# A change to a kernel

A Trainium2 kernel in raw Bass. Each change is traced through the code before it is run; then its result is given, and at the end why.

## The inputs

From the reference program:

~~~python
D_MODEL = 1024
BATCH = 1
SEQ = 512
DEPTH = 1
CHUNK = 64
SB_BLOCK = 128
SB_HEADS = 8
SB_HEAD_DIM = 64
SB_WIDTH = SB_HEADS * SB_HEAD_DIM
RET_HEADS = 8
RET_QK_DIM = 64
RET_V_DIM = 128
RET_QK_WIDTH = RET_HEADS * RET_QK_DIM
RET_V_WIDTH = RET_HEADS * RET_V_DIM
IN_COLS = 3 * SB_WIDTH + 2 * RET_QK_WIDTH + 2 * RET_V_WIDTH
N_BRANCHES = 2
ROPE_BASE = 10000.0
N_GROUPS = 4
EXPERTS_PER_GROUP = 4
N_EXPERTS = N_GROUPS * EXPERTS_PER_GROUP
TOP_K_IN_GROUP = 2
D_FF_EXPERT = 512
EPS = 1e-6
HEAD_DIM = 64
MIX_WIDTH = D_MODEL
N_HEADS_A = (MIX_WIDTH // 2) // HEAD_DIM
N_HEADS_B = (MIX_WIDTH // 2) // HEAD_DIM
D_NOPE = HEAD_DIM
D_ROPE = HEAD_DIM // 2
KV_RANK = 2 * HEAD_DIM
V_DIM = HEAD_DIM
IDX_HEADS = 8
IDX_DIM = HEAD_DIM
TOPK_MAX = 256
Q_BLOCK = 128
DILATED_PATTERNS = ((128, 1), (512, 4), (2048, 16))
CROSS_HEADS = 4
CROSS_HEAD_DIM = D_MODEL // CROSS_HEADS
MEM_TOKENS = 256
D_FF = 4 * D_MODEL
ROPE_THETA = 10000.0
NORM_EPS = 1e-6
_drawn_inputs = setup_inputs
def setup_inputs(seed=0):
    out = dict(first_inputs(seed))
    for name, value in second_inputs(seed + 1).items():
        if name != "x":
            out[name + "_2"] = value
    return out
def setup_inputs(seed=0):
    import zlib
    import numpy as np
    out = dict(_drawn_inputs(seed))
    spreads = {}
    factors = {'b_gate': 3.686,
     'ret_norm_g': 3.066,
     'b_group_router': 3.861,
     'b_expert_router': 4.508,
     'norm_mix_g_2': 3.004,
     'kv_norm_g_2': 8.0,
     'norm_cross_g_2': 8.0,
     'norm_mem_g_2': 8.0,
     'norm_mlp_g_2': 9.664,
     'norm_final_g_2': 7.425}
    for name, (base, spread) in spreads.items():
        noise = np.random.default_rng([zlib.crc32(name.encode()), seed]).standard_normal(out[name].shape)
        drawn = base * np.exp(spread * noise) if base else spread * noise
        out[name] = __import__('jax').numpy.asarray(drawn.astype(out[name].dtype))
    for name, factor in factors.items():
        out[name] = (out[name] * factor).astype(out[name].dtype)
    return out
~~~

## The kernel

This version passes the check below. Parts that the changes do not touch are left out, as marked.

~~~python
import numpy as np
import concourse.bass as bass
from concourse import mybir
F32 = mybir.dt.float32
FR = mybir.dt.float32r
I32 = mybir.dt.int32
U32 = mybir.dt.uint32
ACT = mybir.ActivationFunctionType
ALU = mybir.AluOpType
AX = mybir.AxisListType
P = 128
D = 1024
S = 512
KT = D // P
TB = S // P
# ... lines 16 to 18 left out
NG, NE = 4, 16
NR = NG + NE
FF = 512
# ... lines 22 to 28 left out
CHUNK_COLS = 2048
RING = 2
MOE_RING = 12
MOE_AHEAD = 6
MOE_HI = 4
PAIRS = NE // 2
# ... lines 35 to 40 stand in the diff
                  ("cross", KT), ("mem", KT), ("mlp", KT), ("final", KT), ("eps", 1)]:
    COLS[_name] = _at
    _at += _n
N_COLS = _at
# ... lines 45 to 60 left out
def build(nc, d):
    BASE = 16512
    def at(name, kb, shape, dt=F32):
        return nc.alloc_sbuf_tensor_at(name, shape, dt, offset=BASE + int(kb * 1024))
    def sem(name):
        return nc.alloc_semaphore(name)
# ... lines 67 to 74 left out
    ident = at("ident", 128, [P, P])
# ... lines 76 to 78 left out
    before = at("before", 130, [P, P])
# ... lines 80 to 86 left out
    psum = nc.alloc_psum_tensor("psum", [P, 8, 512], F32)
# ... lines 88 to 94 left out
    def load_chunk(sp, c, i=0):
# ... lines 96 to 100 left out
    def split_hi(act, c, tiles_before, i=0, ti=0):
# ... lines 102 to 106 left out
        act.activation(w_hi[c % RING][:, :], raw[c % RING][:, :], ACT.Copy).then_inc(hi_ready, 1)
    def split_lo(pool, c, i=0):
# ... lines 109 to 111 left out
        pool.tensor_tensor(w_lo[c % RING][:, :], raw[c % RING][:, :], w_hi[c % RING][:, :].bitcast(F32),
                           ALU.subtract).then_inc(lo_ready, 1)
# ... lines 114 to 124 left out
    def dense_sync(sp, name, after=None):
# ... lines 126 to 133 left out
    def dense_pool(pool, name, after=None, halves_first=False, splits=2):
# ... lines 135 to 177 left out
    def three_pass(pe, out, lh, ll, rh, rl, first, last, **more):
        pe.matmul(out, lh, rh, start=first, stop=False, **more)
        pe.matmul(out, lh, rl, start=False, stop=False, **more)
        return pe.matmul(out, ll, rh, start=False, stop=last, **more)
# ... lines 182 to 186 left out
    def dense_pe(pe, name, ah, al, n_tok=S, kts=KT, hooks=None,
# ... lines 188 to 190 left out
        def body(i):
            for b in range(k):
                slot = (c0 + b) % RING
# ... lines 194 to 201 left out
                for m, kt in steps:
                    j = per * b + m
                    bank = (t0 + j) % 4
# ... lines 205 to 223 left out
    def dense_rows(pe, name, ah, al, hooks=None, norm=None):
        c0, t0 = FIRST_CHUNK[name], FIRST_TILE[name]
        for b in range(2):
            slot = (c0 + b) % RING
            wh, wl = (w[slot][:, :].rearrange("p (k n) -> p k n", n=S) for w in (w_hi, w_lo))
            pe.wait_ge(lo_ready, c0 + b + 1)
            for m in range(TB):
                bank = (t0 + m) % 4
# ... lines 232 to 246 left out
    class Norm:
# ... lines 248 to 268 left out
        def wait_split(self, eng, n=KT):
# ... lines 270 to 318 left out
        def vector_split(self, dve, ready=None, between=None):
# ... lines 320 to 323 left out
            def low(kt):
# ... lines 325 to 354 left out
    def link(dve, ins):
        steps["dve"] += 1
        ins.then_inc(dve_step, 1)
        dve.wait_ge(dve_step, steps["dve"])
# ... lines 359 to 457 left out
        for kt in range(4):
            x_low(kt)
        first_low(1, hi_ready, lo_ready)
        for kt in range(4, KT):
            x_low(kt)
        for kt in range(1, 5):
            norm1.add_square(dve, kt)
        split_lo(dve, 1)
        for kt in range(5, KT):
# ... lines 467 to 500 left out
        for kt in range(4):
# ... lines 502 to 504 left out
        for kt in range(4, KT):
            x_high(kt)
        for kt in range(5):
            norm1.square(act, kt)
        split_hi(act, 1, 0)
        for kt in range(5, KT):
# ... lines 511 to 513 left out
        for kt in range(3):
            norm_high(kt)
        split_hi(act, 3, 4)
        for kt in range(3, KT):
# ... lines 518 to 537 left out
    Z = [flat[:, 1536 * b:1536 * b + SPAN] for b in range(2)]
# ... lines 539 to 565 left out
    def sticks_tensor(pe):
# ... lines 567 to 580 left out
        def scores(h):
# ... lines 582 to 597 left out
            firsts = Z[h % 2][:, S:S + 2 * 3 * P].rearrange("p (b n) -> p b n", b=2)[:, :, 0:P]
            pe.matmul(firsts, ident_r[:, :], hide_r[:, :, :], start=False, stop=True, skip_group_check=True)
            o = SEG[2 * P]
            pe.matmul(Z[h % 2][:, o:o + P], ident_r[:, :], hide_r[:, 0, :], start=False, stop=True,
                      skip_group_check=True).then_inc(z_done, 1)
        def logs(h):
# ... lines 604 to 606 left out
            for part, ready, sums, summed in ((l_hi, l_high, s_hi, s_high), (l_lo, l_low, s_lo, s_low)):
                pe.wait_ge(ready, h + 1)
                for j in range(TB):
                    o, n = span(j)
                    pe.matmul(Z[h % 2][:, o:o + n], tri_r[:, :], part[:, o:o + n], start=False, stop=True,
                              skip_group_check=True)
                pe.wait_ge(summed, h + 1)
                for j in range(TB - 1):
                    o, n = span(j + 1)
                    mm = pe.matmul(last(j, n)[:, 0:P], minus_r[:, :], part[:, o:o + P], start=False, stop=True,
                                   skip_group_check=True)
                pe.matmul(last(1, P), minus_r[:, :], sums[:, 0:P], start=False, stop=True, skip_group_check=True)
                mm = pe.matmul(last(0, 2 * P), minus_r[:, :], sums[:, P:3 * P], start=False, stop=True,
                               skip_group_check=True)
# ... lines 621 to 651 left out
    def sticks_vector(dve):
# ... lines 653 to 681 left out
        def low(p):
# ... lines 683 to 709 left out
    def sticks_scalar(act):
# ... lines 711 to 725 left out
        def high(p):
# ... lines 727 to 792 left out
        def move(self, sp, name, out, q, heads=4):
# ... lines 794 to 819 left out
    def gate_scalar(act):
        for name in ("ret_q", "ret_k"):
            dense_act(act, name)
        dense_act(act, "gate_sb", lambda e, i, j, bank: e.activation(
            gate[:, bass.ds(4 * i + j, 1), :], psum[:, bank:bank + 1, :], ACT.Sigmoid,
            bias=cols[:, bass.ds(4 * i + j + COLS["bgate"], 1)]).then_inc(bank_free, 1))
# ... lines 826 to 918 left out
    def retention_vector(dve):
        def decayed(h):
# ... lines 921 to 924 left out
            for j in range(TB):
                o, n = span(j)
                ins = dve.tensor_tensor(prod[h % 3][:, o:o + n], pair_scores(h, o, n), dec[DECAY_AT[h]][:, 0:n], ALU.mult)
# ... lines 928 to 939 left out
    def retention_scalar(act):
        norm_mem.warm_up(act)
        for h in range(HEADS + 1):
            if h < HEADS:
                act.wait_ge(rv_done, h + 1)
                act.activation(ret_y[:, h, :], psum[:, 5 + h % 3, :], ACT.Copy).then_inc(rc_done, 1)
# ... lines 946 to 948 left out
            if h >= 1:
                act.wait_ge(rm_done, h)
                act.activation(ret_rms[h - 1][:, :], psum[:, 5 + (h - 1) % 3, :], ACT.Sqrt, scale=1.0 / RV,
                               bias=col("eps")).then_inc(rr_done, 1)
# ... lines 953 to 955 left out
    g_mul, g_hi, g_lo, m_add, m_hi, m_lo = (
        sem("mix_" + n) for n in ("gated", "gated_high", "gated_low", "sum", "high", "low"))
# ... lines 958 to 988 left out
    def mix_scalar(act):
        t0, c0 = FIRST_TILE["ret_g"], FIRST_CHUNK["ret_g"]
        def high(t):
            act.wait_ge(g_mul, t + 1)
            act.activation(y_hi[:, t, :], g_tmp[t % 4][:, :], ACT.Copy).then_inc(g_hi, 1)
        act.wait_ge(bank_free, t0 + 4)
        for t in range(KT):
# ... lines 996 to 998 left out
            act.activation(g_tmp[t % 4][:, :], psum[:, (t0 + t) % 4, :], ACT.Silu).then_inc(bank_free, 1)
# ... lines 1000 to 1005 left out
        dense_act(act, "gate_ret", lambda e, i, j, bank: e.activation(
            gate2[:, bass.ds(4 * i + j, 1), :], psum[:, bank:bank + 1, :], ACT.Sigmoid,
            bias=cols[:, bass.ds(4 * i + j + COLS["bgate"] + KT, 1)]).then_inc(bank_free, 1))
        norm_mem.act_root(act)
        t0, c0 = FIRST_TILE["ret_out"], FIRST_CHUNK["ret_out"]
        for t in range(KT):
            act.wait_ge(m_add, t + 1)
            act.activation(x_hi[:, t, :], mix[:, t, :], ACT.Copy).then_inc(m_hi, 1)
# ... lines 1014 to 1016 left out
        residual_act(act, "out", norm2, root=False, gained=lambda t: act.activation(
            hn[:, t, :], res[:, t, :], ACT.Copy, scale=col("ffn", t)).then_inc(hn_ready, 1), square_first=True)
    def mix_vector(dve):
# ... lines 1020 to 1037 left out
        def mix_low(t):
            dve.wait_ge(m_hi, t + 1)
            dve.tensor_tensor(x_lo[:, t, :], mix[:, t, :], x_hi[:, t, :].bitcast(F32), ALU.subtract).then_inc(m_lo, 1)
        for t in range(KT):
# ... lines 1042 to 1047 left out
            dve.tensor_tensor(mix[:, t, :], mix[:, t, :], m_tmp[t % 4][:, :], ALU.add).then_inc(m_add, 1)
# ... lines 1049 to 1053 left out
        dve.tensor_reduce(four_sums[:, :], ident[:, :].rearrange("p (g n) -> p n g", n=NR_WIDE), AX.X, ALU.add)
        add_residual(dve, "out", norm2, invert=False)
    def mix_tensor(pe):
        dense_pe(pe, "ret_g", x_hi, x_lo)
        dense_pe(pe, "gate_ret", x_hi, x_lo)
        pe.wait_ge(rr_done, HEADS)
# ... lines 1060 to 1074 stand in the diff
    def small(name, shape, dt=F32):
# ... lines 1076 to 1082 stand in the diff
    lg, gmax, gdif, gexp, gsum, pg = (small(n, [P, TB] + s) for n, s in (
        ("logits", [NR]), ("gmax", []), ("gdif", [NG]), ("gexp", [NG]), ("gsum", []), ("pgroup", [])))
    geq, gord, gtop, goh, gpen = (small(n, [P, TB] + s) for n, s in (
        ("geq", [NG]), ("gord", [NG]), ("gtop", []), ("gone", [NG]), ("gpen", [NG])))
    ml, eeq, eord, etop = (small(n, [P, TB] + s) for n, s in (("masked", [NE]), ("eeq", [NE]), ("eord", [NE]), ("etop", [])))
    best = small("best", [P, 2, TB])
    eoh = small("eone", [P, 2, TB, NE])
    both = small("both", [P, TB, NE])
# ... lines 1091 to 1101 stand in the diff
        hot_done, lists_done = (sem("route_" + n) for n in (
            "in", "logits", "transposed", "rows_read", "rows_stored", "gdif", "gexp", "edif", "eexp", "both", "ranks",
            "one_hot", "lists"))
    RAW_KB = (48, 56, 64, 72, 188, 196, 16, 24, 32, 40, 80, 88)
    HI_KB = (144, 152, 96, 104)
    ring = [at(f"moe_w{s}", RAW_KB[s], [P, CHUNK_COLS]) for s in range(MOE_RING)]
    ring_lo = [at(f"moe_lo{s}", RAW_KB[s], [P, CHUNK_COLS], FR) for s in range(MOE_RING)]
    ring_hi = [at(f"moe_hi{s}", HI_KB[s], [P, CHUNK_COLS], FR) for s in range(MOE_HI)]
    xg = [at(f"moe_x{b}", 176 + 4 * b, [P, D]) for b in range(2)]
    moe_landed = [sem(f"moe_landed{s}") for s in range(MOE_RING // 2)]
    xg_landed = [sem(f"moe_x_landed{b}") for b in range(2)]
    col_done, wait_seen, tokens_ready = sem("moe_column"), sem("moe_wait_seen"), sem("route_tokens")
    def gather(pool, n, b):
        columns = 2 * n + b + 3 if isinstance(n, int) else 4 * (n - 2) + 2 * b + 8
        pool.tensor_copy(token_col[b][:, :], list_tokens[:, bass.ds(2 * n + b, 1)]).then_inc(col_done, 1)
        pool.wait_ge(col_done, columns)
        pool.sem_inc(wait_seen, 1)
        pool.indirect_dma_start(
            out=xg[b][:, :], out_offset=None, in_=hn_rows,
            in_offset=bass.IndirectOffsetOnAxis(ap=token_col[b][:, :].bitcast(U32), axis=0),
            bounds_check=S - 1, oob_is_err=False)\
            .then_inc(xg_landed[b], 16)
    def wide(ap, shape, axis):
        return ap.unsqueeze(axis).to_broadcast(shape)
# ... lines 1126 to 1144 stand in the diff
            if b == 1:
                pe.wait_ge(tr_ev[half], 2 * n + 1)
            for k in range(4):
                mm = pe.transpose(psum[:, 6 + half, k * P:(k + 1) * P],
                                  xg[b][:, (4 * half + k) * P:(4 * half + k + 1) * P], ident[:, :])
            mm.then_inc(tr[half], 1)
    def moe_split_chunk(act, n, s):
        act.wait_ge(moe_landed[s // 2], 32 * n + 32)
        act.wait_ge(moe_used, MOE_RING * n + MOE_RING - MOE_HI + s + 1)
        act.activation(ring_hi[s % MOE_HI][:, :], ring[s][:, :], ACT.Copy).then_inc(moe_high, 1)
# ... lines 1155 to 1162 stand in the diff
                          ALU.subtract).then_inc(moe_low, 1)
# ... lines 1164 to 1172 stand in the diff
        for c in range(MOE_AHEAD):
            if c == 4:
                sp.wait_ge(lg_done, 1)
# ... lines 1176 to 1178 left out
            sp.dma_start(ring[c][:, :], d["w_moe_ahead"][PAIRS - 1, c]).then_inc(moe_landed[c // 2], 16)
    rounds_read = []
    def route_tensor(pe):
# ... lines 1182 to 1209 left out
        def ranks_of_tokens():
            pe.wait_ge(both_done, 1)
            flat_both = both[:, :, :].rearrange("p q e -> p (q e)")
            pe.matmul(psum[:, 6, 0:TB * NE], before[:, :], flat_both, start=True, stop=False, skip_group_check=True)
            for q in range(1, TB + 1):
                mm = pe.matmul(psum[:, 6, q * NE:(TB + 1) * NE], ones[:, :], flat_both[:, 0:(TB + 1 - q) * NE], start=False,
                               stop=(q == TB), skip_group_check=True)
            mm.then_inc(rank_done, 1)
# ... lines 1218 to 1224 stand in the diff
        pe.sem_inc(moe_used, MOE_RING)
        pe.wait_ge(r_in, 96)
        logits()
# ... lines 1228 to 1235 left out
    def route_scalar(act):
# ... lines 1237 to 1250 left out
        def evacuate(t):
            act.wait_ge(tile_done, t0 + t + 1)
            act.activation(kc_out[:, t, :], psum[:, (t0 + t) % 4, 0:MEM], ACT.Copy).then_inc(bank_free, 1)
        act.wait_ge(lgt_done, 1)
        act.activation(lg_t[:, :], psum[:, 7, :], ACT.Copy).then_inc(lgt_read, 1)
        act.wait_ge(n_summed, norm2.u + 1)
        act.activation(tok_rms[:, :], psum[:, 6, :].rearrange("p (q n) -> p q n", n=P)[:, :, 0], ACT.Sqrt, scale=1.0 / D,
                       bias=col("eps"))\
# ... lines 1259 to 1284 left out
    def route_vector(dve):
# ... lines 1286 to 1296 left out
        for q in range(TB):
            ins = dve.scalar_tensor_tensor(out=lg[:, q, :], in0=psum[:, 6, q * NR:(q + 1) * NR],
# ... lines 1299 to 1302 left out
        dve.tensor_tensor(gdif[:, :, :], gl, wide(gmax[:, :], [P, TB, NG], 2), ALU.subtract).then_inc(gdif_done, 1)
        link(dve, dve.tensor_scalar(gpen[:, :, :], goh[:, :, :], BIG, -BIG, ALU.mult, ALU.add))
        ml4 = ml[:, :, :].rearrange("p q (g e) -> p q g e", g=NG)
        for q in range(TB):
            ins = dve.tensor_tensor(ml4[:, q], el[:, q], wide(gpen[:, q, :], [P, NG, 4], 2), ALU.add)
        link(dve, ins)
        first_best(ml[:, :, :], best[:, 0, :], eeq, eord, etop, eoh[:, 0], ranks[:, NG:NG + NE], NE)
        link(dve, dve.scalar_tensor_tensor(out=ml[:, :, :], in0=eoh[:, 0], scalar=-2 * BIG, in1=ml[:, :, :],
                                           op0=ALU.mult, op1=ALU.add))
        first_best(ml[:, :, :], best[:, 1, :], eeq, eord, etop, eoh[:, 1], ranks[:, NG:NG + NE], NE)
        dve.tensor_tensor(edif[:, :], best[:, 1, :], best[:, 0, :], ALU.subtract).then_inc(edif_done, 1)
        dve.tensor_tensor(both[:, :, :], eoh[:, 0], eoh[:, 1], ALU.add).then_inc(both_done, 1)
        for k in range(2):
            dve.tensor_tensor(tagged[:, k], eoh[:, k], wide(dest[:, k * TB:(k + 1) * TB], [P, TB, NE], 2), ALU.mult)
        dve.wait_ge(lo_ready, FIRST_CHUNK["k_mem"] + 1)
        split_lo(dve, FIRST_CHUNK["k_mem"] + 1)
        dve.wait_ge(rank_done, 1)
        dve.tensor_reduce(cmax[:, :], psum[:, 6, TB * NE:(TB + 1) * NE], AX.X, ALU.max)
        for k in range(2):
# ... lines 1322 to 1354 stand in the diff
        link(dve, dve.tensor_reduce(gsum[:, :], gexp[:, :, :], AX.X, ALU.add))
        link(dve, dve.reciprocal(pg[:, :], gsum[:, :]))
        dve.wait_ge(eexp_done, 1)
        link(dve, dve.tensor_scalar(eden[:, :], eexp[:, :], 1.0, None, ALU.add))
        link(dve, dve.reciprocal(einv[:, :], eden[:, :]))
        link(dve, dve.tensor_tensor(gates2[:, 0, :], einv[:, :], pg[:, :], ALU.mult))
# ... lines 1361 to 1368 left out
    def route_gpsimd(pool):
# ... lines 1370 to 1374 left out
                gather(pool, 0, b)
        for b in range(2):
            pool.memset(xg[b][:, :], 0.0).then_inc(col_done, 1)
# ... lines 1378 to 1384 stand in the diff
            with eng.Fori(0, PAIRS) as i:
                body(r * PAIRS + i, i, r)
        return n_rounds
    V_CHUNKS = 4
    vm_hi, vm_lo = (at(f"v_mem_in_{n}", 16 + 8 * i, [P, KT, MEM], FR) for i, n in enumerate(("hi", "lo")))
    vc_out = [at(f"v_mem{m}", kb, [P, D]) for m, kb in enumerate((140, 92))]
    vc_rows = nc.dram_tensor("v_mem_rows", [P, MEM // P, D], F32).ap()
# ... lines 1392 to 1398 stand in the diff
                if s == MOE_RING - 2:
                    sp.wait_ge(kv_moved, 16)
                    sp.wait_ge(m_stored, 32)
                sp.dma_start(ring[s][:, :], d["w_moe"][bass.ds(i, 1), s - MOE_AHEAD].rearrange("a p n -> p (a n)"))\
# ... lines 1403 to 1409 stand in the diff
        for t, rows in ((vm_hi, m_rows[0]), (vm_lo, m_rows[1])):
            sp.wait_ge(moe_used, n_rounds * (MOE_RING * PAIRS) + 8)
            sp.dma_start(t[:, :, :].bitcast(F32), rows).then_inc(vm_landed, 16)
        for s in range(MOE_AHEAD // 2):
            sp.wait_ge(moe_landed[s], n_rounds * (32 * PAIRS) + 32)
            sp.sem_inc(wait_seen, 1)
        sp.wait_ge(moe_low, n_rounds * (MOE_RING * PAIRS) + V_CHUNKS)
        sp.sem_inc(wait_seen, 1)
        for half in range(2):
            sp.wait_ge(tr_ev[half], n_rounds * (2 * PAIRS) + 2)
            sp.sem_inc(wait_seen, 1)
        for b in range(2):
            sp.wait_ge(xg_landed[b], n_rounds * (16 * PAIRS) + 32)
            sp.sem_inc(wait_seen, 1)
        for b in range(2):
            sp.wait_ge(y_stored[b], n_rounds * (16 * PAIRS))
            sp.sem_inc(wait_seen, 1)
    def moe_gpsimd(pool):
        def body(n, i, r):
            for b in range(2):
                pool.tensor_copy(row_col[b][:, :], list_rows[:, bass.ds(2 * n + b, 1)]).then_inc(col_done, 1)
                pool.wait_ge(tr[1], 2 * n + b + 3)
                pool.sem_inc(wait_seen, 1)
                gather(pool, n + 2, b)
# ... lines 1434 to 1441 stand in the diff
                pool.wait_ge(y_stored[b], 16 * n + 16)
                pool.sem_inc(y_free, 1)
        for b in range(2):
            pool.wait_ge(tr[1], b + 1)
            pool.sem_inc(wait_seen, 1)
            gather(pool, 1, b)
        n_rounds = expert_loop(pool, body)
        for b in range(2):
            pool.wait_ge(xg_landed[b], n_rounds * (16 * PAIRS) + 32)
            pool.sem_inc(wait_seen, 1)
# ... lines 1452 to 1473 stand in the diff
            s = 8 + 2 * b + half
            pe.wait_ge(moe_low, MOE_RING * n + s + 1)
# ... lines 1476 to 1482 stand in the diff
            for half in range(2):
                pe.wait_ge(tr_ev[half], 2 * n + 1)
            project(n, 0, 0)
            project(n, 0, 1)
# ... lines 1487 to 1497 stand in the diff
            down(n, 1, 1)
        expert_loop(pe, body, rounds_read[0])
        pe.wait_ge(tr_ev[1], rounds_read[0] * (2 * PAIRS) + 2)
        pe.sem_inc(wait_seen, 1)
        pe.wait_ge(vm_landed, 32)
    def v_mem_tensor(pe, s):
        pe.wait_ge(moe_low, rounds_read[0] * (MOE_RING * PAIRS) + s + 1)
        wh, wl = (t[:, :].rearrange("p (m k n) -> p m k n", k=KT, n=P) for t in (ring_hi[s % MOE_HI], ring_lo[s]))
        for m in range(MEM // P):
            j = 2 * s + m
            if j >= 2:
                pe.wait_ge(v_read, j - 1)
            for kt in range(KT):
# ... lines 1511 to 1543 stand in the diff
            hidden_high(n, 1)
            moe_split_chunk(act, n + 1, 0)
            read_down(n, 0, 1)
            moe_split_chunk(act, n + 1, 1)
            moe_rows_high(act, n + 1, 1)
            read_down(n, 1, 0)
            moe_split_chunk(act, n + 1, 2)
            read_down(n, 1, 1)
# ... lines 1552 to 1575 stand in the diff
            moe_low_chunk(dve, n, 11)
            moe_rows_low(dve, n + 1, 0)
            hidden_low(n, 1)
# ... lines 1579 to 1582 left out
        n_rounds = expert_loop(dve, body)
# ... lines 1584 to 1611 left out
    def combine_vector(dve):
        def add(n):
# ... lines 1614 to 1624 left out
        def low(q):
            dve.wait_ge(y_split, q + 1)
            dve.tensor_tensor(x_lo[:, :, q * P:(q + 1) * P], hy[q % 2][:, :, :],
                              x_hi[:, :, q * P:(q + 1) * P].bitcast(F32), ALU.subtract).then_inc(xq_low, 1)
# ... lines 1629 to 1631 left out
        dve.tensor_tensor(gw[:, :, 1, :], wide(g1, [P, KT, HD], 2), wide(g1, [P, KT, HD], 2), ALU.mult).then_inc(g_squared, 1)
        def both(q):
            dve.wait_ge(ys1, q + 1)
            dve.scalar_tensor_tensor(out=ysum[:, q, :], in0=yrow[1][q][:, :], scalar=gates2[:, 1, q:q + 1],
                                     in1=ysum[:, q, :], op0=ALU.mult, op1=ALU.add).then_inc(ys2, 1)
# ... lines 1637 to 1658 left out
        dve.scalar_tensor_tensor(out=end_mean[:, 0:TB], in0=s1, scalar=1.0 / D, in1=end_eps[:, :],
                                 op0=ALU.mult, op1=ALU.add).then_inc(tok_steps, 1)
        dve.wait_ge(tok_steps, TOK_ROOTED)
        link(dve, dve.reciprocal(end_r[:, :], end_rms[:, :]))
        dve.tensor_copy(end_wide[:, :, :], wide(end_r[:, :], [P, 2 * TB, P], 2)).then_inc(tok_steps, 1)
# ... lines 1664 to 1667 left out
    def combine_scalar(act):
        def gated(q):
            act.wait_ge(yrows_landed[q], 32)
            act.activation(ysum[:, q, :], yrow[0][q][:, :], ACT.Copy, scale=gates2[:, 0, q:q + 1]).then_inc(ys1, 1)
# ... lines 1672 to 1676 left out
        def high(q):
            act.wait_ge(y_scaled, q + 1)
            act.activation(x_hi[:, :, q * P:(q + 1) * P], hy[q % 2][:, :, :], ACT.Copy).then_inc(y_split, 1)
        def v_mem_out(j):
            s, m = j // 2, j % 2
            act.wait_ge(v_done, j + 1)
            act.activation(vc_out[m][:, 256 * s:256 * s + 256], psum[:, 7 * (j % 2), 0:256], ACT.Copy).then_inc(v_read, 1)
# ... lines 1684 to 1715 left out
        for kt in range(KT):
# ... lines 1717 to 1742 left out
    bias = at("kept_bias", 178, [P, SPAN])
# ... lines 1744 to 1776 left out
    KEYS_C, KEYS_T = FIRST_CHUNK["keys"], FIRST_TILE["keys"]
# ... lines 1778 to 1793 left out
        for to, of, n in KEY_SWAPS:
# ... lines 1795 to 1885 left out
        for src, r, odd in ((k_both, HD, 0), (k_r, 0, 1)):
# ... lines 1887 to 1895 left out
    def project_vector(dve):
# ... lines 1897 to 1901 left out
        for table in (cos_k, sin_k):
            ins = dve.tensor_tensor(table[:, :], table[:, :], r12[:, :], ALU.mult)
# ... lines 1904 to 1909 left out
        for kt in range(KT // 2):
# ... lines 1911 to 1914 left out
        for kt in range(KT // 2, KT):
# ... lines 1916 to 1961 left out
    def project_tensor(pe):
# ... lines 1963 to 1966 left out
        def keys(m, half):
            slot = KEYS_C % RING
# ... lines 1969 to 2042 left out
    def first_scores(pe):
# ... lines 2044 to 2046 left out
        for qt in reversed(range(TB)):
            n = P * (qt + 1)
            out = first_wide if qt == TB - 1 else first_rest[:, SEG[n] - S:SEG[n] - S + n]
            mm = pe.matmul(out, q_a[:, 0, qt * P:(qt + 1) * P], k_a[:, 0, 0:n], start=(qt != 0), stop=True,
                           skip_group_check=True)
            if qt in (TB - 1, 0):
                mm.then_inc(s_done, 1)
    def attend_tensor(pe):
# ... lines 2055 to 2090 left out
        def transposes(h):
# ... lines 2092 to 2097 left out
            for j in range(TB):
                o, n = span(j)
                for qt in range(j, TB):
                    src = SEG[P * (qt + 1)] + P * j
                    dst = o + P * (qt - j)
# ... lines 2103 to 2134 left out
    def attend_vector(dve):
        def low(p):
# ... lines 2137 to 2187 left out
    def weigh(act, h, part):
        b = h % 3
        for qt in ((3,), (2, 1, 0))[part]:
# ... lines 2191 to 2195 left out
            ins = act.activation(score_of(h)[:, SEG[n]:SEG[n] + n], score_of(h)[:, SEG[n]:SEG[n] + n], ACT.Exp,
                                 bias=snmax[b][:, qt:qt + 1], scale=-1.0, accum_out=ssum[b][:, qt:qt + 1])
        if part:
            ins.then_inc(s_exp, 1)
    def attend_scalar(act):
        def high(p):
# ... lines 2202 to 2267 left out
    def cross_stage_scalar(act):
# ... lines 2269 to 2283 left out
        def high(t):
# ... lines 2285 to 2296 left out
    def cross_stage_vector(dve):
# ... lines 2298 to 2315 left out
        def low(t):
# ... lines 2317 to 2441 left out
    def mlp_vector(dve):
        def low(g, t):
# ... lines 2444 to 2481 left out
        for kt in range(KT):
# ... lines 2483 to 2485 left out
    def mlp_tensor(pe):
# ... lines 2487 to 2494 left out
        for q in range(TB):
            pe.matmul(psum[:, 4, q:q + 1], norm_end2.sum[:, q * P:(q + 1) * P], ones[:, 0:1], start=(q == 0), stop=False,
                      skip_group_check=True)
        for q in range(TB):
            if q % 2 == 0:
                pe.wait_ge(n_squared, KT * (norm_end2.u + 1) + q // 2)
            mm = pe.matmul(psum[:, 4, q:q + 1], norm_end2.sq[1][:, q * P:(q + 1) * P], ones[:, 0:1], start=False, stop=True,
                           skip_group_check=True)
# ... lines 2503 to 2588 left out
def _layout(v):
# ... lines 2590 to 2656 left out
    small = np.concatenate([a["w_group_router"][0], a["w_expert_router"][0]], axis=1)
    return {
# ... lines 2659 to 2667 left out
        "ident": np.eye(P, dtype=f32), "neg_tri": -(i[:, None] >= i[None, :]).astype(f32),
        "before": (i[:, None] < i[None, :]).astype(f32),
        "cos64": np.cos(angle(FREQ)).astype(f32), "sin64": np.sin(angle(FREQ)).astype(f32),
        "cos32": np.cos(angle(FREQ_R)).astype(f32), "sin32": np.sin(angle(FREQ_R)).astype(f32),
# ... lines 2672 to 2680 stand in the diff
    from concourse.bass_utils import run_bass_kernel_spmd as _run
    nc = _bacc.Bacc("TRN2", target_bir_lowering=False, num_devices=1)
    arrays, d = {}, {}
# ... lines 2684 to 2691 left out
~~~

## The check

Each version is built for the chip and then run in the instruction-level simulator with its race detector on. The run must end, and the outputs must be finite and agree with the reference within bounds. A version can fail by a data race, a semaphore race, a deadlock, NaN or inf, wrong values, a read of memory that it has not written, or a refusal by the build. The simulator fills memory that was never written with NaN and refuses most reads of bytes that still belong to an earlier tile.

## Change 1, to the kernel above

~~~diff
--- before.py
+++ after.py
@@ -35,6 +35,8 @@
 SEG = {512: 0, 384: 512, 128: 896, 256: 1024}
 SPAN = 1280
 NR_WIDE = 32
+SLOTS = 96
+WINDOWS = -(-S // SLOTS)
 COLS = {}
 _at = 0
 for _name, _n in [("mix", KT), ("bgate", 2 * KT), ("ret", KT), ("ffn", KT), ("end1", KT), ("mix2", KT), ("kv", 1),
@@ -1060,15 +1062,15 @@
         norm_mem.pe(pe)
         dense_pe(pe, "ret_out", y_hi, y_lo, norm=Parts(g_lo))
         dense_pe(pe, "out", x_hi, x_lo, norm=Parts(m_lo))
-    LISTS = NE * TB + 4
+    LISTS = NE * WINDOWS + 4
     hn_rows = nc.dram_tensor("hn_rows", [S, D], F32).ap()
     expert_rows = nc.dram_tensor("expert_rows", [2 * S + P, D], F32).ap()
     list_rows = at("list_rows", 139, [P, LISTS], I32)
-    list_tokens = at("list_tokens", 139.28125, [P, LISTS], I32)
-    row_col = [at(f"row_col{b}", 139.5625 + b / 32, [P, 1], I32) for b in range(2)]
-    token_col = [at(f"token_col{b}", 139.625 + b / 32, [P, 1], I32) for b in range(2)]
-    rounds_i = at("rounds_i", 139.6875, [P, 1], I32)
-    gates2 = at("expert_gates", 139.75, [P, 2, TB])
+    list_tokens = at("list_tokens", 139.40625, [P, LISTS], I32)
+    row_col = [at(f"row_col{b}", 139.8125 + b / 32, [P, 1], I32) for b in range(2)]
+    token_col = [at(f"token_col{b}", 139.875 + b / 32, [P, 1], I32) for b in range(2)]
+    rounds_i = at("rounds_i", 139.9375, [P, 1], I32)
+    gates2 = at("expert_gates", 139.96875, [P, 2, TB])
     hn_tok = [at(f"hn_tok{q}", kb, [P, D]) for q, kb in enumerate((160, 164, 96, 100))]
     w_router = at("w_router", 168, [P, KT, NR_WIDE])
     _small = [170.0]
@@ -1076,7 +1078,7 @@
         t = at("r_" + name, _small[0], shape, dt)
         _small[0] += (int(np.prod(shape[1:])) * 4 + 31) // 32 * 32 / 1024
         return t
-    b_router, ranks, firsts, dest = (small(n, [P, w]) for n, w in (("bias", NR), ("ranks", NR), ("firsts", P + TB),
+    b_router, ranks, firsts, dest = (small(n, [P, w]) for n, w in (("bias", NR), ("ranks", NR), ("firsts", P + WINDOWS),
                                                                    ("dest", 2 * TB)))
     four_sums = small("four_sums", [P, NR_WIDE])
     tok_rms, tok_rstd = small("rms", [P, TB]), small("rstd", [P, TB])
@@ -1091,11 +1093,11 @@
     edif, eexp, eden, einv = (small(n, [P, TB]) for n in ("edif", "eexp", "eden", "einv"))
     pick = small("pick", [P, 2, TB, NE])
     rank, window, w1, slot = (small(n, [P, 2, TB]) for n in ("rank", "window", "w1", "slot"))
-    tagged, in_window = small("tagged", [P, 2, TB, NE]), small("in_window", [P, 2 * TB, TB])
-    lists_f = small("lists", [P, NE * TB])
+    tagged, in_window = small("tagged", [P, 2, TB, NE]), small("in_window", [P, 2 * TB, WINDOWS])
+    lists_f = small("lists", [P, NE * WINDOWS])
     lg_t = at("r_logits_t", 194, [P, S])
     slot_hot = at("r_slot_hot", 184, [P, 2 * TB, P])
-    list_hot = at("r_list_hot", 204, [P, 2 * TB, TB, NE])
+    list_hot = at("r_list_hot", 204, [P, 2 * TB, WINDOWS, NE])
     cmax, rounds = small("cmax", [P, 1]), small("rounds", [P, 1])
     lgt_done, lgt_read = sem("route_logits_t"), sem("route_logits_t_read")
     r_in, lg_done, tr_done, tr_read, hn_stored, gdif_done, gexp_done, edif_done, eexp_done, both_done, rank_done, \
@@ -1126,19 +1128,19 @@
     kc_out = at("k_mem", 80, [P, KT, MEM])
     kc_rows = nc.dram_tensor("k_mem_rows", [P, KT, MEM], F32).ap()
     kv_moved = sem("kv_moved")
-    xt_hi = [at(f"moe_xt_hi{b}", 160 + 4 * b, [P, KT, P], FR) for b in range(2)]
-    xt_lo = [at(f"moe_xt_lo{b}", 8 + 4 * b, [P, KT, P], FR) for b in range(2)]
-    hid = [at(f"moe_h{b}", 140 + 2 * b, [P, FF]) for b in range(2)]
-    hidt_hi = [at(f"moe_ht_hi{b}", 168 + 2 * b, [P, FF // P, P], FR) for b in range(2)]
-    hidt_lo = [at(f"moe_ht_lo{b}", 172 + 2 * b, [P, FF // P, P], FR) for b in range(2)]
+    xt = [at(f"moe_xt{b}", (160, 8)[b], [P, KT, 2 * SLOTS], FR) for b in range(2)]
+    rest = [at(f"moe_rest{m}", (14, 204)[m], [P, FF // P, SLOTS]) for m in range(2)]
+    hid = [at(f"moe_h{b}", 140 + 2 * b, [P, FF // P, SLOTS]) for b in range(2)]
+    hidt_hi = [at(f"moe_ht_hi{b}", 168 + 2 * b, [P, FF // P, SLOTS], FR) for b in range(2)]
+    hidt_lo = [at(f"moe_ht_lo{b}", 172 + 2 * b, [P, FF // P, SLOTS], FR) for b in range(2)]
+    aside_read, parts_added = sem("moe_aside_read"), sem("moe_parts_added")
     yo = [at(f"moe_y{b}", 4 * b, [P, D]) for b in range(2)]
     y_stored = [sem(f"moe_y_stored{b}") for b in range(2)]
     tr = [sem(f"moe_x_transposed{b}") for b in range(2)]
     tr_high = sem("moe_x_high")
     tr_ev = [sem(f"moe_x_low{b}") for b in range(2)]
-    moe_high, moe_low, moe_used, y_free, silu_done, h_ready, ht_done, ht_high, ht_read, yy_read, credits = (
-        sem("moe_" + n) for n in ("high", "low", "used", "y_free", "silu", "hidden", "hidden_t", "hidden_t_high",
-                                  "hidden_t_low", "down_read", "credits"))
+    moe_high, moe_low, moe_used, y_free, silu_done, h_ready, ht_high, ht_read, yy_read = (
+        sem("moe_" + n) for n in ("high", "low", "used", "y_free", "silu", "hidden", "hidden_high", "hidden_low", "down_read"))
     def moe_rows_t(pe, n, b):
         pe.wait_ge(xg_landed[b], 16 * n + 16)
         for half in range(2):
@@ -1155,8 +1157,9 @@
     def moe_rows_high(act, n, b):
         for half in range(2):
             act.wait_ge(tr[half], 2 * n + b + 1)
-            act.activation(xt_hi[b][:, 4 * half:4 * half + 4, :].rearrange("p k n -> p (k n)"),
-                           psum[:, 6 + half, :], ACT.Copy).then_inc(tr_high, 1)
+            act.activation(xt[b][:, 4 * half:4 * half + 4, 0:SLOTS],
+                           psum[:, 6 + half, :].rearrange("p (k n) -> p k n", n=P)[:, :, 0:SLOTS], ACT.Copy)\
+               .then_inc(tr_high, 1)
     def moe_low_chunk(dve, n, s):
         dve.wait_ge(moe_high, MOE_RING * n + s + 1)
         dve.tensor_tensor(ring_lo[s][:, :], ring[s][:, :], ring_hi[s % MOE_HI][:, :].bitcast(F32),
@@ -1164,9 +1167,9 @@
     def moe_rows_low(dve, n, b):
         for half in range(2):
             dve.wait_ge(tr_high, 4 * n + 2 * b + half + 1)
-            dve.tensor_tensor(xt_lo[b][:, 4 * half:4 * half + 4, :].rearrange("p k n -> p (k n)"),
-                              psum[:, 6 + half, :],
-                              xt_hi[b][:, 4 * half:4 * half + 4, :].rearrange("p k n -> p (k n)").bitcast(F32),
+            dve.tensor_tensor(xt[b][:, 4 * half:4 * half + 4, SLOTS:2 * SLOTS],
+                              psum[:, 6 + half, :].rearrange("p (k n) -> p k n", n=P)[:, :, 0:SLOTS],
+                              xt[b][:, 4 * half:4 * half + 4, 0:SLOTS].bitcast(F32),
                               ALU.subtract).then_inc(tr_ev[half], 1)
     def route_sync(sp):
         norm2.wait_inverted(sp)
@@ -1218,7 +1221,7 @@
         def lists_of_experts():
             pe.wait_ge(hot_done, 1)
             for c in range(2 * TB):
-                mm = pe.matmul(psum[:, 6, 0:TB * NE], slot_hot[:, c, :],
+                mm = pe.matmul(psum[:, 6, 0:WINDOWS * NE], slot_hot[:, c, :],
                                list_hot[:, c, :, :].rearrange("p w e -> p (w e)"),
                                start=(c == 0), stop=(c == 2 * TB - 1))
             mm.then_inc(lists_done, 1)
@@ -1322,33 +1325,33 @@
             ins = dve.tensor_tensor(pick[:, k], psum[:, 6, 0:TB * NE].rearrange("p (q e) -> p q e", e=NE),
                                     eoh[:, k], ALU.mult)
         link(dve, ins)
-        dve.tensor_scalar(rounds[:, :], cmax[:, :], float(P + 1), 1.0, ALU.is_ge, ALU.add)
+        dve.tensor_scalar(rounds[:, :], cmax[:, :], float(SLOTS + 1), 1.0, ALU.is_ge, ALU.add)
         for k in range(2):
             ins = dve.tensor_reduce(rank[:, k, :], pick[:, k], AX.X, ALU.add)
         link(dve, ins)
-        link(dve, dve.tensor_scalar(w1[:, :, :], rank[:, :, :], float(P), None, ALU.is_ge))
-        for n in (2, 3):
-            src, dst = (w1, window) if n == 2 else (window, w1)
-            dve.scalar_tensor_tensor(out=rounds[:, :], in0=cmax[:, :], scalar=float(n * P + 1), in1=rounds[:, :],
+        link(dve, dve.tensor_scalar(w1[:, :, :], rank[:, :, :], float(SLOTS), None, ALU.is_ge))
+        for n in range(2, WINDOWS):
+            src, dst = (w1, window) if n % 2 == 0 else (window, w1)
+            dve.scalar_tensor_tensor(out=rounds[:, :], in0=cmax[:, :], scalar=float(n * SLOTS + 1), in1=rounds[:, :],
                                      op0=ALU.is_ge, op1=ALU.add)
-            link(dve, dve.scalar_tensor_tensor(out=dst[:, :, :], in0=rank[:, :, :], scalar=float(n * P),
+            link(dve, dve.scalar_tensor_tensor(out=dst[:, :, :], in0=rank[:, :, :], scalar=float(n * SLOTS),
                                                in1=src[:, :, :], op0=ALU.is_ge, op1=ALU.add))
-        link(dve, dve.scalar_tensor_tensor(out=slot[:, :, :], in0=w1[:, :, :], scalar=-float(P),
+        link(dve, dve.scalar_tensor_tensor(out=slot[:, :, :], in0=w1[:, :, :], scalar=-float(SLOTS),
                                            in1=rank[:, :, :], op0=ALU.mult, op1=ALU.add))
         slot8, window8 = (t[:, :, :].rearrange("p k q -> p (k q)") for t in (slot, w1))
         dve.tensor_tensor(slot_hot[:, :, :], wide(firsts[:, 0:P], [P, 2 * TB, P], 1), wide(slot8, [P, 2 * TB, P], 2),
                           ALU.is_equal)
-        link(dve, dve.tensor_tensor(in_window[:, :, :], wide(firsts[:, P:P + TB], [P, 2 * TB, TB], 1),
-                                    wide(window8, [P, 2 * TB, TB], 2), ALU.is_equal))
-        for v in range(TB):
+        link(dve, dve.tensor_tensor(in_window[:, :, :], wide(firsts[:, P:P + WINDOWS], [P, 2 * TB, WINDOWS], 1),
+                                    wide(window8, [P, 2 * TB, WINDOWS], 2), ALU.is_equal))
+        for v in range(WINDOWS):
             ins = dve.tensor_tensor(list_hot[:, :, v, :], tagged[:, :, :, :].rearrange("p k q e -> p (k q) e"),
                                     wide(in_window[:, :, v], [P, 2 * TB, NE], 2), ALU.mult)
         ins.then_inc(hot_done, 1)
         dve.tensor_copy(rounds_i[:, :], rounds[:, :])
         split_lo(dve, FIRST_CHUNK["k_mem"] + 2)
         dve.wait_ge(lists_done, 1)
-        link(dve, dve.tensor_scalar(lists_f[:, :], psum[:, 6, 0:TB * NE], 2.0 * S, None, ALU.add))
-        link(dve, dve.tensor_copy(list_rows[:, 0:TB * NE], lists_f[:, :]))
+        link(dve, dve.tensor_scalar(lists_f[:, :], psum[:, 6, 0:WINDOWS * NE], 2.0 * S, None, ALU.add))
+        link(dve, dve.tensor_copy(list_rows[:, 0:WINDOWS * NE], lists_f[:, :]))
         dve.tensor_scalar(list_tokens[:, :], list_rows[:, :], 3 * S - 1, None, ALU.bitwise_and)\
            .then_inc(tokens_ready, 1)
         dve.wait_ge(gexp_done, 1)
@@ -1378,7 +1381,7 @@
         first_rows()
     def rounds_of(eng):
         eng.wait_ge(tokens_ready, 1)
-        return eng.value_load(rounds_i[0:1, 0:1], min_val=1, max_val=TB)
+        return eng.value_load(rounds_i[0:1, 0:1], min_val=1, max_val=WINDOWS)
     def expert_loop(eng, body, n_rounds=None):
         n_rounds = rounds_of(eng) if n_rounds is None else n_rounds
         with eng.Fori(0, n_rounds) as r:
@@ -1392,7 +1395,7 @@
     vm_landed, v_done, v_read, v_moved = (sem("v_mem_" + n) for n in ("in_landed", "tiles", "read", "moved"))
     def moe_sync(sp):
         n_rounds = rounds_of(sp)
-        sp.wait_ge(credits, 1)
+        sp.wait_ge(parts_added, 2)
         def body(n, i, r):
             for s in range(MOE_AHEAD, MOE_RING):
                 sp.wait_ge(moe_used, MOE_RING * n + s + 1)
@@ -1403,7 +1406,7 @@
                   .then_inc(moe_landed[s // 2], 16)
             for s in range(MOE_AHEAD):
                 sp.wait_ge(moe_used, MOE_RING * n + MOE_RING + s + 1)
-                ahead = i + ((n + (4 * PAIRS + 1) - n_rounds * PAIRS) >> 5 & 1)
+                ahead = i + ((n + (8 * PAIRS + 1) - n_rounds * PAIRS) >> 6 & 1)
                 sp.dma_start(ring[s][:, :], d["w_moe_ahead"][bass.ds(ahead, 1), s].rearrange("a p n -> p (a n)"))\
                   .then_inc(moe_landed[s // 2], 16)
         expert_loop(sp, body, n_rounds)
@@ -1434,8 +1437,8 @@
                 pool.wait_ge(yy_read, 4 * n + 2 * b + 4)
                 pool.sem_inc(wait_seen, 1)
                 pool.indirect_dma_start(
-                    out=expert_rows, in_=yo[b][:, :], in_offset=None,
-                    out_offset=bass.IndirectOffsetOnAxis(ap=row_col[b][:, :].bitcast(U32), axis=0),
+                    out=expert_rows, in_=yo[b][0:SLOTS, :], in_offset=None,
+                    out_offset=bass.IndirectOffsetOnAxis(ap=row_col[b][0:SLOTS, :].bitcast(U32), axis=0),
                     bounds_check=2 * S - 1, oob_is_err=False)\
                     .then_inc(y_stored[b], 16)
             for b in range(2):
@@ -1452,22 +1455,22 @@
     def moe_tensor(pe):
         pe.sem_inc(yy_read, 2)
         pe.sem_inc(y_free, 2)
-        pe.sem_inc(credits, 1)
+        pe.sem_inc(parts_added, 2)
         def project(n, b, m):
+            pe.wait_ge(parts_added, 4 * n + 2 * b + m + 1)
             for kt in range(KT):
                 s = 4 * b + 2 * m + kt // 4
-                cols512 = slice((kt % 4) * FF, (kt % 4 + 1) * FF)
                 if kt % 4 == 0:
                     pe.wait_ge(moe_low, MOE_RING * n + s + 1)
-                mm = three_pass(pe, psum[:, 2 * b + m, :], xt_hi[b][:, kt, :], xt_lo[b][:, kt, :],
-                                ring_hi[s % MOE_HI][:, cols512], ring_lo[s][:, cols512], kt == 0, kt == KT - 1)
+                for f in range(FF // P):
+                    c = (kt % 4) * FF + f * P
+                    bank, at_f = 2 * m + f // 2, 2 * SLOTS * (f % 2)
+                    pe.matmul(psum[:, bank, at_f:at_f + 2 * SLOTS], ring_hi[s % MOE_HI][:, c:c + P], xt[b][:, kt, :],
+                              start=(kt == 0 and f % 2 == 0), stop=False, skip_group_check=True)
+                    mm = pe.matmul(psum[:, bank, at_f + SLOTS:at_f + 2 * SLOTS], ring_lo[s][:, c:c + P],
+                                   xt[b][:, kt, 0:SLOTS], start=False, stop=(kt == KT - 1), skip_group_check=True)
                 if kt % 4 == 3:
                     mm.then_inc(moe_used, 1)
-        def hidden_t(n, b):
-            pe.wait_ge(h_ready, 2 * n + b + 1)
-            for k in range(4):
-                mm = pe.transpose(psum[:, 2 * b, k * P:(k + 1) * P], hid[b][:, k * P:(k + 1) * P], ident[:, :])
-            mm.then_inc(ht_done, 1)
         def down(n, b, half):
             if half == 0:
                 pe.wait_ge(ht_read, 2 * n + b + 1)
@@ -1476,7 +1479,7 @@
             pe.wait_ge(yy_read, 4 * n + 2 * b + half + 1)
             for k in range(4):
                 cols512 = slice(k * FF, (k + 1) * FF)
-                mm = three_pass(pe, psum[:, 4 + half, :], hidt_hi[b][:, k, :], hidt_lo[b][:, k, :],
+                mm = three_pass(pe, psum[0:SLOTS, 4 + half, :], hidt_hi[b][:, k, :], hidt_lo[b][:, k, :],
                                 ring_hi[s % MOE_HI][:, cols512], ring_lo[s][:, cols512], k == 0, k == 3)
             mm.then_inc(moe_used, 1)
         def body(n, i, r):
@@ -1487,11 +1490,9 @@
             for half in range(2):
                 pe.wait_ge(tr_ev[half], 2 * n + 2)
             project(n, 1, 0)
-            hidden_t(n, 0)
             project(n, 1, 1)
             moe_rows_t(pe, n + 1, 0)
             down(n, 0, 0)
-            hidden_t(n, 1)
             down(n, 0, 1)
             moe_rows_t(pe, n + 1, 1)
             down(n, 1, 0)
@@ -1511,33 +1512,41 @@
                 mm = three_pass(pe, psum[:, 7 * (j % 2), 0:2 * P], vm_hi[:, kt, m * P:(m + 1) * P],
                                 vm_lo[:, kt, m * P:(m + 1) * P], wh[:, :, kt, :], wl[:, :, kt, :], kt == 0, kt == KT - 1)
             mm.then_inc(v_done, 1)
+    def parts_of(m):
+        return psum[:, 2 * m:2 * m + 2, 0:4 * SLOTS].rearrange("p b (f t n) -> p b f t n", t=2, n=SLOTS)
     def moe_scalar(act):
         act.wait_ge(m_stored, 32)
         def silu(n, b):
-            act.wait_ge(moe_used, MOE_RING * (n + 1) + 4 * b + 2)
-            act.activation(hid[b][:, :], psum[:, 2 * b, :], ACT.Silu).then_inc(silu_done, 1)
+            act.wait_ge(parts_added, 4 * n + 2 * b + 3)
+            act.activation(hid[b][:, :, :], hid[b][:, :, :], ACT.Silu).then_inc(silu_done, 1)
+        def read_rest(n, b, m):
+            act.wait_ge(moe_used, MOE_RING * (n + 1) + 4 * b + 2 * m + 2)
+            act.activation(rest[m][:, :, :].rearrange("p (b f) n -> p b f n", f=2), parts_of(m)[:, :, :, 1, :], ACT.Copy)               .then_inc(aside_read, 1)
         def hidden_high(n, b):
-            act.wait_ge(ht_done, 2 * n + b + 1)
-            act.activation(hidt_hi[b][:, :, :].rearrange("p k n -> p (k n)"), psum[:, 2 * b, :], ACT.Copy)\
-               .then_inc(ht_high, 1)
+            act.wait_ge(h_ready, 2 * n + b + 1)
+            act.activation(hidt_hi[b][:, :, :], hid[b][:, :, :], ACT.Copy).then_inc(ht_high, 1)
         def read_down(n, b, half):
             if half == 0:
                 act.wait_ge(y_free, 2 * n + b + 1)
             act.wait_ge(moe_used, MOE_RING * (n + 1) + 8 + 2 * b + half + 1)
-            act.activation(yo[b][:, half * 512:half * 512 + 512], psum[:, 4 + half, :], ACT.Copy)\
+            act.activation(yo[b][0:SLOTS, half * 512:half * 512 + 512], psum[0:SLOTS, 4 + half, :], ACT.Copy)\
                .then_inc(yy_read, 1)
         def body(n, i, r):
             moe_split_chunk(act, n, 3)
             moe_split_chunk(act, n, 4)
+            read_rest(n, 0, 0)
+            moe_split_chunk(act, n, 5)
             silu(n, 0)
-            moe_split_chunk(act, n, 5)
             moe_split_chunk(act, n, 6)
+            read_rest(n, 0, 1)
             moe_split_chunk(act, n, 7)
             moe_split_chunk(act, n, 8)
             hidden_high(n, 0)
+            read_rest(n, 1, 0)
             moe_split_chunk(act, n, 9)
             silu(n, 1)
             moe_split_chunk(act, n, 10)
+            read_rest(n, 1, 1)
             moe_split_chunk(act, n, 11)
             moe_rows_high(act, n + 1, 0)
             read_down(n, 0, 0)
@@ -1552,24 +1561,30 @@
         n_rounds = expert_loop(act, body)
         moe_split_chunk(act, n_rounds * PAIRS, 3)
     def moe_vector(dve):
+        def add_parts(n, b, m, out):
+            dve.wait_ge(aside_read, 4 * n + 2 * b + m + 1)
+            dve.tensor_tensor(out[:, :, :].rearrange("p (b f) n -> p b f n", f=2), parts_of(m)[:, :, :, 0, :],
+                              rest[m][:, :, :].rearrange("p (b f) n -> p b f n", f=2), ALU.add).then_inc(parts_added, 1)
         def gated(n, b):
+            add_parts(n, b, 1, rest[1])
             dve.wait_ge(silu_done, 2 * n + b + 1)
-            dve.wait_ge(moe_used, MOE_RING * (n + 1) + 4 * b + 4)
-            dve.tensor_tensor(hid[b][:, :], hid[b][:, :], psum[:, 2 * b + 1, :], ALU.mult).then_inc(h_ready, 1)
+            dve.wait_ge(parts_added, 4 * n + 2 * b + 4)
+            dve.tensor_tensor(hid[b][:, :, :], hid[b][:, :, :], rest[1][:, :, :], ALU.mult).then_inc(h_ready, 1)
         def hidden_low(n, b):
             dve.wait_ge(ht_high, 2 * n + b + 1)
-            dve.tensor_tensor(hidt_lo[b][:, :, :].rearrange("p k n -> p (k n)"), psum[:, 2 * b, :],
-                              hidt_hi[b][:, :, :].rearrange("p k n -> p (k n)").bitcast(F32), ALU.subtract)\
+            dve.tensor_tensor(hidt_lo[b][:, :, :], hid[b][:, :, :], hidt_hi[b][:, :, :].bitcast(F32), ALU.subtract)\
                .then_inc(ht_read, 1)
         def body(n, i, r):
             moe_low_chunk(dve, n, 3)
             moe_low_chunk(dve, n, 4)
+            add_parts(n, 0, 0, hid[0])
             moe_low_chunk(dve, n, 5)
             moe_low_chunk(dve, n, 6)
             gated(n, 0)
             moe_low_chunk(dve, n, 7)
             moe_low_chunk(dve, n, 8)
             hidden_low(n, 0)
+            add_parts(n, 1, 0, hid[1])
             moe_low_chunk(dve, n, 9)
             moe_low_chunk(dve, n, 10)
             gated(n, 1)
@@ -2672,9 +2687,9 @@
         "cos_k": cos_k.astype(f32), "sin_k": sin_k.astype(f32),
         "decay": decay.astype(f32), "dil_bias": dil_bias.astype(f32), "causal": causal.astype(f32),
         "ranks": np.broadcast_to(np.concatenate([4.0 - np.arange(4), 16.0 - np.arange(16)]), (P, NR)).astype(f32),
-        "firsts": np.broadcast_to(np.concatenate([np.arange(P), np.arange(TB)]), (P, P + TB)).astype(f32),
+        "firsts": np.broadcast_to(np.concatenate([np.arange(P), np.arange(WINDOWS)]), (P, P + WINDOWS)).astype(f32),
         "dest": (np.arange(2 * TB)[None, :] * P + i[:, None] - 2 * S).astype(f32),
-        "empty": np.full((P, NE * TB + 4), 2 * S, np.int32),
+        "empty": np.full((P, NE * WINDOWS + 4), 2 * S, np.int32),
     }
 def kernel(**inputs):
     import concourse.bacc as _bacc
~~~

### Trace

1. Hunks in order.
- Constants: `SLOTS = 96`, `WINDOWS = 6`.
- Lists: `LISTS` goes from 68 to 100; `list_tokens` through `gates2` move within KiB 139.
- `firsts`, `in_window`, `lists_f` grow in the `small` area; `list_hot` at 204 becomes [P, 8, 6, 16].
- Buffers: `xt[b]` replaces `xt_hi`/`xt_lo`; `rest[m]` is new at 14 and 204; `hid` and `hidt_*` are reshaped; semaphores `aside_read` and `parts_added` are added, `ht_done` and `credits` removed.
- `moe_rows_high`/`moe_rows_low` write the halves of `xt[b]`.
- `lists_of_experts` writes 96 columns of bank 6.
- `route_vector`: thresholds in units of 96, six windows.
- `rounds_of` max 6; `moe_sync` waits `parts_added >= 2`; `ahead` uses a new shift.
- Scatter and `read_down` use partitions 0:96.
- `project` swaps operand roles and uses banks 2m, 2m+1; `hidden_t` is removed; `down` writes 96 partitions.
- New `read_rest`, `add_parts`; `silu`, `gated`, `hidden_high`, `hidden_low` are rewired.
- Host tables resized.

2. List offsets. Each list is 400 B; 0.40625 KiB is 416 B. `list_tokens` ends at byte 816 past 139, and `row_col` starts at 832. `gates2` (32 B) ends exactly at 140. No overlap.

3. `small` area from 170 KiB, printed items in bytes: 96+96+544+32 = 768; `four_sums`, rms 192; `lg`..`pg` 544; `geq`..`gpen` 288; `ml`..`etop` 800; `best`, `eoh`, `both` 800; `edif`.. 128; `pick` 512; `rank`.. 128; `tagged` 512; `in_window` 192; `lists_f` 384; `cmax`, `rounds` 64. Total 5312 B, below 6144 B where `xg[0]` starts at 176.

4. New buffers. `xt[b]` is 8×192×4 = 6144 B: 160–166 and 8–14, inside the old ranges 160–168 and 8–16. `rest[0]` is 1536 B at 14–15.5, ahead of `ring[6]` at 16. `list_hot` is 3072 B at 204–207; 16512 + 211968 = 228480 B, under 229376. `ring[5]` spans 196–204, so it touches but does not overlap. `rest[1]` reuses `list_hot` bytes: PE reads those in `lists_of_experts`, and `read_rest(0,0,1)` waits on a later matmul's `moe_used`. The Trainium skill ("TensorE: Matmul & The Clock Gate") states that matmuls start and end in program order, so the reuse is ordered. `rest` is written by `read_rest` before `add_parts` reads it, via `aside_read`.

5. Windows. The loop runs n = 2, 3, 4, 5 with destinations `window`, `w1`, `window`, `w1`; the final value lands in `w1`, which `slot` reads. `rounds` reaches at most 1+1+4 = 6. Consecutive `rounds` updates have a linked instruction between them. Slots stay below 96, so list partitions 96–127 hold 0 + 2S, out of bounds and skipped. Largest list index: last n = 47, `gather(n+2)` column 2·49+1 = 99 < 100.

6. `ahead`: (n + 65 − 8R) >> 6 & 1. R=1: n=0..6 gives 57..63 → 0, n=7 gives 64 → 1. R=6: n=0 gives 17, n=47 gives 64. Only the last trip adds one, as intended.

7. PSUM accumulation in `project`. f=0 and f=2 start banks 2m and 2m+1 at kt=0, clearing bits over the bank; f=1 and f=3 then write columns 192:384 with `start=False` onto clear bits and overwrite. The second matmul adds Wlo·xhi onto columns 96:192 of each piece, already set by the first. Part 0 is Whi·xhi, part 1 is Whi·xlo + Wlo·xhi; their sum is the three-pass product, laid out [feature, f, slot], which `down` takes as `hidt[:, k, :]` with M = 96. 384 columns fit a bank.

8. `parts_added` counts. It starts at 2; `add_parts` number j = 4n+2b+m brings it to j+3. `project` j waits j+1, meaning `add_parts` j−2, the last reader of the same banks, is done; that one waited `aside_read` j−1, so the ACT read is done too. j=0, 1 are met by the two credits. `silu` waits 4n+2b+3 (its own m=0 add); `gated` waits 4n+2b+4 (m=1). `read_rest` waits `moe_used` 12(n+1)+4b+2m+2: for n=0, b=0, m=0 that is 14, the second increment of `project(0,0,0)` after the 12 credits. ACT then DVE touch a bank in sequence, with one PSUM input on DVE.

9. Does the wait in `moe_sync` stay unambiguous? The old `credits` had one increment. Now `sp.wait_ge(parts_added, 2)` is met by `pe.sem_inc(parts_added, 2)`, and DVE increments follow only after `project(0,0,0)`, which PE issues after that `sem_inc`. Value 2 can therefore only come from the PE credit. But `project(0,0,0)` needs chunks 0 and 1, which `route_sync` loads earlier, so the DVE increment to 3 is not ordered after SP's wait; a `wait_ge` passes either way. The credit is a single jump from 0 to 2: PE's first wait for value 1 sits inside it, as does `yy_read` wait 1 after `sem_inc(yy_read, 2)` in the passing code, and is issued by the same sequencer after the increment.

10. WAR on `rest[m]`. `read_rest` j writes after `project` j, which waited for `add_parts` j−2. For m=0 that closes it. For m=1, `rest[1]` is also read by the multiply in `gated`, after `add_parts`. `read_rest(n,1,1)` follows `hidden_high(n,0)` on ACT, which waited `h_ready` 2n+1; `read_rest(n+1,0,1)` follows `hidden_high(n,1)`. Closed by `h_ready`.

11. WAR on `hid[b]`. `add_parts(n+1,b,0)` overwrites what `hidden_high(n,b)` and `hidden_low(n,b)` read. DVE waited `ht_high` for the former. For the latter, PE's `down(n,b,0)` waited `ht_read`, and `project(n+1,…)` → `read_rest` → `aside_read` carries it forward.

12. Removed `hidden_t` carried `h_ready`; that wait moves to `hidden_high`. WAR on `hidt_hi[b]` against `down(n−1,b,*)`: `h_ready` descends from `project(n,b,1)`, later in PE order. `hidden_low` reads `hid` written by `gated`, covered through `h_ready` → `ht_high`.

13. Deadlock, n=0. `project(0,0,0)` needs `moe_low` 2 (prologue). ACT split 3 needs `moe_used` 12, split 4 needs 13, `read_rest` 14, split 5 needs 14. DVE lows 3, 4, then `add_parts` → 3. `project(0,0,1)` needs low 4: → 16. ACT `silu`, split 6 (15), `read_rest(0,0,1)` (16), split 7 (16). DVE `gated(0,0)` → 4. `project(0,1,0)` needs 3 and lows 4, 5: → 18. Split 8 (17), `hidden_high`, `read_rest` (18); DVE lows 7, 8, `hidden_low`, add → 5. `project(0,1,1)` → 20; splits 10, 11 need 19, 20. DVE `gated(0,1)` precedes low 11 and needs from ACT only `silu(0,1)` and `read_rest(0,1,1)`. No cycle.

14. After the loop, `v_mem_tensor` writes bank 0 after `vm_landed`; the last bank-0 reader, `add_parts(last,1,0)`, is ordered through `ht_read` in `down(n,1,0)`. `yo` rows 96–127 are neither written nor read. The first-use waits in the left-out prologue are not visible.

15. No fault followed from any step. The riskiest new access is the ACT overwrite of `rest[1]` against the multiply in `gated`, closed by `act.wait_ge(h_ready, 2 * n + b + 1)`; next is the shared wait of step 9. The version is expected to pass.

Verdict before the run: it passes the check (chance of passing: 77 in 100).

### Result

The version passed the check. It also gave the right result on a Trainium2 chip.

## Why change 1 passed

A near version read memory that it had not written, or went out of bounds:

~~~text
RuntimeError: Attempt to read data for sbuf tensor moe_y0_257 (id: 214) accessed memory that's potentially conflicting with
  - raw0_49 (line 66, 
~~~

From that version to this one:

~~~diff
--- before.py
+++ after.py
@@ -1438,6 +1438,6 @@
                 pool.sem_inc(wait_seen, 1)
                 pool.indirect_dma_start(
-                    out=expert_rows, in_=yo[b][:, :], in_offset=None,
-                    out_offset=bass.IndirectOffsetOnAxis(ap=row_col[b][:, :].bitcast(U32), axis=0),
+                    out=expert_rows, in_=yo[b][0:SLOTS, :], in_offset=None,
+                    out_offset=bass.IndirectOffsetOnAxis(ap=row_col[b][0:SLOTS, :].bitcast(U32), axis=0),
                     bounds_check=2 * S - 1, oob_is_err=False)\
                     .then_inc(y_stored[b], 16)
~~~

The change moves the down projection to 96 partitions. `down` writes `psum[0:SLOTS, 4 + half, :]`, and `read_down` fills only `yo[b][0:SLOTS, half * 512:half * 512 + 512]`. No printed line writes partitions 96–127 of `yo[b]`. In the kernel before the change, `read_down` wrote `yo[b][:, …]` on all 128 partitions, which protected the full-height scatter.

The near version kept `in_=yo[b][:, :]` with `row_col[b][:, :]`, so the scatter's source still named those 32 partitions. The message names `moe_y0_257`, which is `yo[0]` at 0–4 KiB, in conflict with `raw0_49`, an earlier tensor whose placement is left out and likely covers the same bytes. The rule comes from the message and the check: most reads of bytes still owned by an earlier tile are refused, this scatter's source among them. The indices on those partitions are 0 + 2S = 1024, above `bounds_check=2 * S - 1` = 1023, and the read was refused anyway. The near version on a chip: not run.

The line that keeps the version right is `in_=yo[b][0:SLOTS, :]` with `ap=row_col[b][0:SLOTS, :]`, matching the partitions `read_down` writes.

The trace in hindsight. The forecast was right. Step 14 decided it: "`yo` rows 96–127 are neither written nor read", the point the near version broke; step 15 ranked `rest[1]` and step 9 above it as risks. Step 3 summed printed `small` items only, step 13 took the first `moe_low` counts from the left-out prologue, step 14 named those unseen waits, and step 9 leaned on a passing-code analogy. The run with the race detector settles these: no semaphore race on `parts_added`, no overlap reported, no hang.

To carry over. When a change narrows the partitions a producer writes (`[0:SLOTS]`), check that every reader of that buffer, an indirect DMA's source and its index column included, is narrowed to match. Out-of-bounds indices on the extra partitions did not excuse the read in the simulator.
